# A change to a kernel

A Trainium2 kernel in raw Bass. Each change is traced through the code before it is run; then its result is given, and at the end why.

## The inputs

From the reference program:

~~~python
D_MODEL = 2048
BATCH = 1
SEQ = 256
DEPTH = 1
GRID_W = 64
MIX_WIDTH = D_MODEL
CONV_WIDTH = MIX_WIDTH // 2
NA_HEADS = 16
NA_HEAD_DIM = (MIX_WIDTH - CONV_WIDTH) // NA_HEADS
NA_WIDTH = NA_HEADS * NA_HEAD_DIM
CONV_KERNEL = 31
WIN_ROWS_MAX = 8
WIN_COLS = 16
D_FF = 4 * D_MODEL
IN_COLS = 2 * CONV_WIDTH + 3 * NA_WIDTH
RMS_EPS = 1e-6
LN_EPS = 1e-5
NEG_INF = -1e30
MLA_HEADS = 16
Q_LORA = 512
KV_LORA = 512
QK_NOPE = 128
QK_ROPE = 64
V_HEAD = 128
QK_HEAD = QK_NOPE + QK_ROPE
ROPE_THETA = 10000.0
Q_BLOCK = 128
SGU_WIDTH = D_MODEL
SGU_GROUPS = 8
SGU_GROUP_DIM = SGU_WIDTH // SGU_GROUPS
CHUNK = 128
PEER_HEADS = 8
N_KEYS = 128
N_EXPERTS = N_KEYS * N_KEYS
PEER_TOPK = 16
KEY_DIM = 128
TOKEN_BLOCK = 128
EPS = 1e-6
OFF_CQ = Q_LORA
OFF_CKV = OFF_CQ + KV_LORA
OFF_KPE = OFF_CKV + QK_ROPE
OFF_SGU = OFF_KPE + 2 * SGU_WIDTH
IN_COLS_2 = OFF_SGU + 2 * D_MODEL
_drawn_inputs = setup_inputs
def setup_inputs(seed=0):
    out = dict(first_inputs(seed))
    for name, value in second_inputs(seed + 1).items():
        if name != "x":
            out[name + "_2"] = value
    return out
def setup_inputs(seed=0):
    import zlib
    import numpy as np
    out = dict(_drawn_inputs(seed))
    spreads = {}
    factors = {'b_dw': 3.148,
     'conv_ln_b': 4.581,
     'rpb': 6.706,
     'g_norm1_2': 2.685,
     'g_q_a_2': 8.0,
     'g_kv_a_2': 5.564,
     'sgu_ln_g_2': 5.312,
     'sgu_ln_b_2': 26.381,
     'b_spatial_2': 3.853,
     'b_gate_2': 22.818,
     'g_norm2_2': 8.0}
    for name, (base, spread) in spreads.items():
        noise = np.random.default_rng([zlib.crc32(name.encode()), seed]).standard_normal(out[name].shape)
        drawn = base * np.exp(spread * noise) if base else spread * noise
        out[name] = __import__('jax').numpy.asarray(drawn.astype(out[name].dtype))
    for name, factor in factors.items():
        out[name] = (out[name] * factor).astype(out[name].dtype)
    return out
~~~

## The kernel

This version passes the check below. Parts that the changes do not touch are left out, as marked.

~~~python
from contextlib import ExitStack
import concourse.bass as bass
import numpy as np
from concourse import mybir
F32 = mybir.dt.float32
F32R = mybir.dt.float32r
I32 = mybir.dt.int32
U32 = mybir.dt.uint32
U8 = mybir.dt.uint8
ACT = mybir.ActivationFunctionType
ALU = mybir.AluOpType
AX = mybir.AxisListType
P = 128
T = 256
NH = T // P
D = 2048
# ... lines 17 to 29 left out
GROUPS, GD = 8, 256
PH, NKEYS, TOPK = 8, 128, 16
PICKS = PH * TOPK
RING = 4
KPE_W = 256
GR = 8
# ... lines 36 to 73 left out
class Core:
    def __init__(self, nc, ctx):
# ... lines 76 to 83 left out
        self.at = (nc.sbuf_base + 31) // 32 * 32
# ... lines 85 to 88 left out
        self.ring = sb("ring", [P, RING, 4, 512])
# ... lines 90 to 95 left out
        self.landed = [sem(f"slab_landed{i}") for i in range(RING)]
        self.high_ready = sem("high_ready")
        self.low_ready = sem("low_ready")
        self.slabs_used = sem("slabs_used")
# ... lines 100 to 103 left out
    def place(self, name, shape, dt=F32, at=None):
        at = self.at if at is None else self.arena + at
        size = 4 * int(np.prod(shape[1:]))
        self.at = at + (size + 31) // 32 * 32
        return self.nc.alloc_sbuf_tensor_at(name, shape, dt, offset=at)
    def scratch(self, at, *buffers):
        self.at = self.arena + at
# ... lines 111 to 113 left out
    def new(self, *names):
        self.stage += 1
        sems = [self.nc.alloc_semaphore(f"{n}_{self.stage}") for n in names]
        self.past += sems
        return sems
# ... lines 119 to 131 left out
    def load_slab(self, sp, dma, tile, i, first=False):
        if not first:
            sp.wait_ge(self.low_ready, (tile - 1) * (2 * RING) + (2 * i + 2))
        src = dma(i)
        if isinstance(src, tuple):
            for n in range(2):
                sp.dma_start(self.ring[:, i, :, n * T:(n + 1) * T], src[n]).then_inc(self.landed[i], 16)
            return
        sp.dma_start(self.ring[:, i, :, 0:src.shape[-1]], src).then_inc(self.landed[i], 16)
    def split_high(self, act, tile, i, w=512):
        act.wait_ge(self.landed[i], tile * 16 + (self.paired * 16 + 16))
        act.wait_ge(self.slabs_used, tile * RING + (i + 1))
        for two in (slice(0, 2), slice(2, 4)):
            self.nc.scalar.copy(self.wh[:, i % 2, two, 0:w], self.ring[:, i, two, 0:w]).then_inc(self.high_ready, 1)
    def split_high_part(self, act, tile, i, part):
        if part == 0:
            act.wait_ge(self.landed[i], tile * 16 + (self.paired * 16 + 16))
            act.wait_ge(self.slabs_used, tile * RING + (i + 1))
        two = slice(2 * part, 2 * part + 2)
        self.nc.scalar.copy(self.wh[:, i % 2, two], self.ring[:, i, two]).then_inc(self.high_ready, 1)
    def split_low(self, dve, tile, i, w=512):
        for part, two in enumerate((slice(0, 2), slice(2, 4))):
            dve.wait_ge(self.high_ready, tile * (2 * RING) + (2 * i + part + 1))
            self.nc.vector.tensor_tensor(self.wl[:, i % 2, two, 0:w], self.ring[:, i, two, 0:w],
                                         self.wh[:, i % 2, two, 0:w].bitcast(F32), ALU.subtract).then_inc(self.low_ready, 1)
    def multiply_slab(self, pe, tile, i, out, th, tl, chunk, start, stop, w=512, low_chunk=None):
        mm = self.nc.tensor.matmul
        low_chunk = chunk if low_chunk is None else low_chunk
        for k in range(4):
            if k % 2 == 0:
                pe.wait_ge(self.low_ready, tile * (2 * RING) + (2 * i + k // 2 + 1))
# ... lines 163 to 170 left out
        last.then_inc(self.slabs_used, 1)
def multiply_last_slab(core, pe, tile, i, out, th, tl, chunk, first_half_done):
    mm = core.nc.tensor.matmul
    for half in range(NH):
        for k in range(4):
            if half == 0 and k % 2 == 0:
                pe.wait_ge(core.low_ready, tile * (2 * RING) + (2 * i + k // 2 + 1))
# ... lines 178 to 183 left out
        last.then_inc(core.slabs_used if half else first_half_done, 1)
def tile_view(w, col, width=512):
    rows = w.rearrange("(s c p) n -> s p c n", c=4, p=P)
    def slab(i):
        return rows[i, :, :, bass.ds(col, width)]
# ... lines 189 to 201 left out
def dense(core, name, n, source, evacuate, nexts, w=512, dve_slab=None, before=None,
          act_tile=None, dve_tile=None, act_slab=None, pool_part=None, after_slab=None, pe_slab=None, block=None, p0=0):
    nc, base, outs = core.nc, core.tiles, core.outs
    split = core.ahead
    core.ahead = 1 if nexts is not None else 0
    next_w = nexts(0).shape[-1] if nexts is not None else 0
    def slabs(t):
# ... lines 209 to 212 left out
    with ExitStack() as local:
# ... lines 214 to 253 left out
        def _(act):
            def read_out(t, parity):
                act.wait_ge(core.slabs_used, (t + base) * RING + (RING + 2))
                for half in range(NH):
                    evacuate(act, t, half, core.ps[:, 2 * (parity ^ p0) + half, 0:w]).then_inc(core.outs_free, 1)
            def tile(t, parity):
                for i in range(RING):
                    if i in slabs(t):
# ... lines 262 to 266 left out
            else:
                for t in range(n):
                    for i in range(RING):
                        if i in slabs(t):
# ... lines 271 to 287 left out
        def _(dve):
            if dve_tile is not None or dve_slab is not None:
                for t in range(n):
                    for i in range(RING):
                        if i in slabs(t):
# ... lines 293 to 297 left out
            else:
                for i in slabs(0):
# ... lines 300 to 326 left out
def residual_tile_stage(core, block, branch, eps, gain_name, junk, nexts=None, evacuate=None, next_w=512):
    nc, base, outs, x = core.nc, core.tiles, core.outs, core.x
    core.ahead = 1
    ms, rf, tmp, parts, parts_x = (core.small[:, a:b] for a, b in ((0, 2), (2, 4), (4, 6), (16, 24), (24, 32)))
    steps, mean_ready, rooted, x_ready, x_turned, x_high, x_low, x_sums = core.new(
# ... lines 332 to 345 left out
    def _(pe):
# ... lines 347 to 358 left out
        def row_block(i, k, halves=range(NH)):
            pe.wait_ge(x_low, 4 * i + k + 5 if i else 4 * halves[0] + k + 1)
            if k % 2 == 0:
                pe.wait_ge(core.low_ready, base * (2 * RING) + (2 * i + k // 2 + 1))
# ... lines 363 to 369 left out
            if k == 3 and halves[-1] == NH - 1:
                last.then_inc(core.slabs_used, 1)
# ... lines 372 to 383 left out
    def _(act):
# ... lines 385 to 396 left out
        def squares(q):
            act.wait_ge(x_ready, 2 * q + 2)
            for half in range(NH):
                if q:
                    act.wait_ge(x_sums, 2 * q - 1 + half)
                nc.scalar.activation(junk[:, half, :], x[:, half, cols(q)], ACT.Square,
# ... lines 403 to 424 left out
        if evacuate is not None:
            act.wait_ge(core.slabs_used, base * RING + (RING + 2))
# ... lines 427 to 489 left out
def mlp_stage(core, block, w_up, w_down, gain_row, gains, total, gained, nexts, scratch, junk):
    nc, base, outs = core.nc, core.tiles - 1, core.outs - 1
# ... lines 492 to 495 left out
    done, core.ahead, LAST = RING + core.ahead, 1, QUARTERS - 1
    def up(q, n):
        return lambda i: up_rows[i, :, :, bass.ds(q * D + n * 512, 512)]
    def down(q, n):
        return lambda i: down_rows[q * 4 + i, :, :, n * 512:(n + 1) * 512]
    with ExitStack() as local:
        core.local = local
        cleared, squared, turned, f_high, f_low, gains_in, added, summed, scaled = core.new(
            "cleared", "squared", "turned", "f_high", "f_low", "gain_rows_in", "quarters_added", "squares_summed",
            "branch_scaled")
        first_half_done, last_read, last_squared = core.new("first_half_done", "last_tile_read", "last_tile_squared")
# ... lines 507 to 552 left out
        def _(act):
            def read_out(q, n):
                tile = q * (2 * NT) + (base + n)
                act.wait_ge(core.slabs_used, tile * RING + (RING + 2))
# ... lines 557 to 564 left out
            def square(n):
                act.wait_ge(core.outs_free, (LAST * (2 * NT) + outs + NT + n) * 2 + 6)
                for half in range(NH):
                    if n:
                        act.wait_ge(summed, 2 * n - 1 + half)
                    nc.scalar.activation(junk[:, half, :], total[:, half, n * 512:(n + 1) * 512], ACT.Square,
                                         accum_out=parts[:, 4 * half + n:4 * half + n + 1]).then_inc(summed, 1)
# ... lines 572 to 598 left out
        def _(dve):
            nc.vector.memset(core.small[:, 62:63], 0.0).then_inc(f_low, 2)
            def read_out(q, n):
                tile = q * (2 * NT) + (base + NT + n)
                dve.wait_ge(core.slabs_used, tile * RING + (RING + 2))
# ... lines 604 to 644 left out
    def last_square(act, half):
        act.wait_ge(last_read, half + 1)
        act.wait_ge(summed, 2 * NT - 2)
        nc.scalar.activation(junk[:, half, :], total[:, half, end], ACT.Square,
# ... lines 649 to 655 left out
    def read_second(dve):
        dve.wait_ge(core.slabs_used, last_tile * RING + (RING + 2))
# ... lines 658 to 670 left out
def load_biases(sp, rpb, bias, biases_in, n):
    row, k = n // ROWS, n % ROWS
    half, r = row // (P // GRID_W), row % (P // GRID_W)
    src = bass.AP(rpb.tensor, (WR - 1 + k - row) * (2 * WC - 1) + WC - GRID_W,
# ... lines 675 to 693 left out
        at = (0 if t < 4 else 2 * CW) + t % 4 * T
# ... lines 695 to 698 left out
def mixing_stage(core, block, ins, nexts, b):
    nc, base, outs, x = core.nc, core.tiles, core.outs, core.x
    w_in, w_out, rpb, gain_row = (ins[n][0] for n in ("w_in", "w_out", "rpb", "post_mix_g"))
    core.ahead = 1
    const_in, gain_rows_in, rows_in, taps_in, rows_turned, rows_copied, taps_turned, taps_copied = core.new(
        "const_in", "first_rows_in", "rows_in", "taps_in", "rows_turned", "rows_copied", "taps_turned", "taps_copied")
    table_in, = core.new("table_in")
    x_in = core.new(*[f"x_in_{q}" for q in range(4)])
    x_turned, x_high, x_low, x_sums, mean_ready, x_rooted, factored = core.new(
# ... lines 708 to 710 left out
    (upper_biases_in, lower_biases_in, windows_made, gates_ready, pads, ones_in, gated_turned, gated_laid, taps) = core.new(
        "upper_biases_in", "lower_biases_in", "windows_made", "gates_ready", "pads", "ones_in", "gated_turned", "gated_laid",
        "taps_done")
    (mean, centred, squared, var, var_in, rooted, normed, sig, affine, silu, c_high, c_low, stat_steps) = core.new(
        "mean", "centred", "squared", "var", "var_in", "rooted", "normed", "sigmoid", "affine", "silu_ready", "conv_high",
        "conv_low", "stat_steps")
    (qk_turned, qk_laid, scored, masked, exps, inverted, evened, evened_act, probs_turned, probs_laid, mixed, a_high, a_low) = core.new(
        "qk_turned", "qk_laid", "scored", "masks_and_peaks", "exps_ready", "inverted", "probs_even", "probs_even_by_act", "probs_turned",
        "probs_laid", "mixed", "attended_high", "attended_low")
    gains_in, summed, scaled = core.new("gain_rows_in", "squares_summed", "branch_scaled")
    first_half_done, last_squared = core.new("first_half_done", "last_tile_squared")
    first_taps, = core.new("first_taps")
# ... lines 723 to 731 left out
    def used(t):
        return core.slabs_used, base * RING + last_mixing_slab(t) + 3
# ... lines 734 to 745 left out
    def head_biases(h, half):
        m = b.bias[:, h, half]
        return bass.AP(m.tensor, m.offset + GRID_W - 1, [list(m.ap[0]), [GRID_W, ROWS], [-1, GRID_W]])
# ... lines 749 to 772 left out
    def _(pool):
# ... lines 774 to 780 left out
        for odd in range(2):
# ... lines 782 to 784 left out
            reach = bass.AP(reach.tensor, reach.offset + GRID_W - 1, [list(reach.ap[0]), [GRID_W, ROWS], [-1, GRID_W]])
# ... lines 786 to 792 left out
    def _(pe):
# ... lines 794 to 809 left out
        def first_slab(i):
            for k in range(4):
                pe.wait_ge(x_low, 4 * i + k + 1)
                if k % 2 == 0:
                    pe.wait_ge(core.low_ready, 2 * i + k // 2 + 1)
# ... lines 815 to 822 left out
            last.then_inc(core.slabs_used, 1)
# ... lines 824 to 890 left out
        for s in range(MIX_SLABS):
# ... lines 892 to 916 left out
            if s in laid_at:
                sum_conv(laid_at.index(s))
# ... lines 919 to 923 left out
    def _(act):
# ... lines 925 to 1015 left out
        def square(t, half):
            if t > IN_TILES or half == 0:
                act.wait_ge(summed, t - IN_TILES)
            n = 4 * half + t - IN_TILES
            return nc.scalar.activation(b.junk[:, half, :], bank(t, half), ACT.Square, accum_out=parts[:, n:n + 1])
        def sums(t):
# ... lines 1022 to 1024 left out
            square(t, 1).then_inc(summed, 1)
# ... lines 1026 to 1073 left out
    def _(dve):
# ... lines 1075 to 1094 left out
        nc.vector.memset(core.small[:, 8:9], 0.0).then_inc(core.slabs_used, 2)
# ... lines 1096 to 1170 left out
        def branch_scale(t):
# ... lines 1172 to 1175 left out
            dve.wait_ge(summed, t - IN_TILES + 1)
# ... lines 1177 to 1217 left out
    def last_square(act, half):
# ... lines 1219 to 1224 left out
        nc.scalar.activation(b.junk[:, half, :], bank(LAST_TILE, half), ACT.Square,
# ... lines 1226 to 1248 left out
def latent_hooks(core, lat, ch, cl, kr, cos, sin, positions, junk, few):
# ... lines 1250 to 1257 left out
    (pos_in, sums, mean_ready, rooted, done, scaled, turned, high, low, angles, tables, kr_ready, kr_turned,
     kr_read) = core.new(
        "pos_in", "sums_ready", "mean_ready", "rooted", "dve_done", "normed", "turned", "high", "low",
        "angles", "tables", "kr_ready", "kr_turned", "kr_read")
    squares, = core.scratch(junk, ("junk", [P, 4, LORA]))
# ... lines 1263 to 1361 left out
def latent_dense(core, block, source, ch, cl, q, kv, nexts, mix, cos, sin, t1_at, t2_at):
    nc, base, outs = core.nc, core.tiles, core.outs
    split, core.ahead = core.ahead, 1
    rotating, rotated = core.new("rotation_steps", "rotated")
# ... lines 1366 to 1385 left out
    def _(act):
        def read_out(s):
            act.wait_ge(core.slabs_used, base * RING + s + 3)
# ... lines 1389 to 1421 left out
def sgu_hooks(core, u, v, w, g_rows, b_rows, w_in, g_in, b_in, scratch):
    nc = core.nc
    outs = core.outs
    (turned, w_ready, sums, sums_dve, centred, mean_ready, rooted, done, scaled, normed, mixed, read) = core.new(
        "turned", "w_ready", "sums_by_act", "sums_by_dve", "centred", "mean_ready", "rooted", "dve_done",
        "scaled", "normed", "mixed", "read")
    wt, junk = core.scratch(scratch, ("w_spatial_t", [P, GROUPS, P]), ("junk", [P, D]))
# ... lines 1429 to 1450 left out
    def by_scalar(act, slab):
        if slab == 0:
            act.wait_ge(core.outs_free, outs * 2 + 4)
            nc.scalar.activation(junk[:], v[:, 0, :], ACT.Identity, accum_out=mean[:, 0:1]).then_inc(sums, 1)
        if slab in (2, 3):
            act.wait_ge(sums, slab - 1)
            act.wait_ge(centred, slab - 1)
            nc.scalar.activation(junk[:], v[:, slab - 2, :], ACT.Square, accum_out=ms[:, slab - 2:slab - 1]).then_inc(sums, 1)
# ... lines 1459 to 1509 left out
def gates_and_heads_stage(core, block, source, b_gate, q, kv, kr, rotated, masks, ob, nexts, scratch, few, z_th, z_tl):
    nc, base, outs = core.nc, core.tiles, core.outs
    split, core.ahead = core.ahead, 1
    n, tiles = 2 * D // 512, D // 512
    slabs = n * RING
# ... lines 1515 to 1518 left out
    with ExitStack() as local:
        core.local = local
        (b_in0, b_in1, opened, scaled, merged, stepped, qk_copied, qr_copied, masked, peaked, exps, probs_copied,
         inverted, normed, masks_made, z_turned, z_high, z_low) = core.new(
# ... lines 1523 to 1525 left out
        g, pieces, qk_t, qr_t, s, pt = core.scratch(
# ... lines 1527 to 1530 left out
        after = Named()
        after.z_low = z_low
# ... lines 1533 to 1554 left out
        def read_out_of(dve, t):
            dve.wait_ge(b_in[t % 2], t // 2 * 16 + 16)
            dve.wait_ge(core.slabs_used, (t + base) * RING + (RING + 2))
# ... lines 1558 to 1561 left out
            for half in range(NH):
                nc.vector.scalar_tensor_tensor(out=g[:, half, :], in0=core.ps[:, 2 * (t % 2) + half, :],
                                               scalar=core.factor[:, half:half + 1], in1=pieces[:, t % 2],
# ... lines 1565 to 1579 left out
        after.read_out_last = lambda dve: read_out_of(dve, n - 1)
        after.merge_last = lambda dve: merge_of(dve, n - 1)
        after.turn, after.high, after.low = turn_merged, high_merged, low_merged
# ... lines 1583 to 1587 left out
        def _(sp):
            def load_b(t):
                if t >= 2:
                    sp.wait_ge(core.outs_free, (t - 2 + outs) * 2 + 6)
                sp.dma_start(pieces[:, t % 2], b_gate[b_cols(t)].partition_broadcast(P)).then_inc(b_in[t % 2], 16)
            sp.wait_ge(core.slabs_used, base * RING + 2)
# ... lines 1594 to 1603 left out
        def _(pe):
# ... lines 1605 to 1640 left out
            for slab in range(slabs):
# ... lines 1642 to 1654 left out
        def _(act):
# ... lines 1656 to 1677 left out
            for slab in range(slabs + 1):
# ... lines 1679 to 1686 left out
        after.open_last = lambda act: open_gates_of(act, n - 1)
# ... lines 1688 to 1694 left out
        def _(dve):
# ... lines 1696 to 1713 left out
            for slab in range(slabs + 1):
# ... lines 1715 to 1727 left out
def best_keys(core, dve, step, u, sub, b):
# ... lines 1729 to 1734 left out
    step.all(*[v.max_index(b.best_at[:, s, 8:16], b.best[:, s, 8:16], b.rest[:, s, :]) for s in range(2)],
             v.tensor_tensor(b.cand[:].rearrange("p (a b) -> p a b", a=TOPK),
                             b.best[:, 0, :].unsqueeze(2).broadcast_to([P, TOPK, TOPK]),
                             b.best[:, 1, :].unsqueeze(1).broadcast_to([P, TOPK, TOPK]), ALU.add))
# ... lines 1739 to 1744 left out
    step.all(v.max_index(b.top_at[:, 8:16], top[:, 8:16], b.cand_rest[:]))
    step.all(v.tensor_scalar(b.place_u[:, 0, :], b.top_at[:], 4, None, ALU.logical_shift_right),
             v.tensor_scalar(b.place_u[:, 1, :], b.top_at[:], 15, None, ALU.bitwise_and))
    step.all(v.tensor_copy(b.place_f[:], b.place_u[:]))
def experts_of_pairs(core, dve, step, u, sub, b):
    v, wide = core.nc.vector, [P, TOPK, TOPK]
    hot = core.const[:, C_IOTA:C_IOTA + TOPK].unsqueeze(1).broadcast_to(wide)
    step.all(*[v.tensor_tensor(b.one_hot[:, s], hot, b.place_f[:, s, :].unsqueeze(2).broadcast_to(wide), ALU.is_equal)
               for s in range(2)])
    step.all(*[v.tensor_tensor(b.one_hot[:, s], b.one_hot[:, s], b.best_f[:, s, :].unsqueeze(1).broadcast_to(wide),
                               ALU.mult) for s in range(2)])
    where = slice(u * TOPK, (u + 1) * TOPK)
    step.all(*[v.tensor_reduce(b.keys_of[:, s, where], b.one_hot[:, s], AX.X, ALU.add) for s in range(2)])
    step.all(v.scalar_tensor_tensor(out=b.expert_f[:], in0=b.keys_of[:, 0, where], scalar=float(NKEYS),
                                    in1=b.keys_of[:, 1, where], op0=ALU.mult, op1=ALU.add))
    v.tensor_copy(b.index[:, where], b.expert_f[:]).then_inc(b.picked, 1)
class Named:
# ... lines 1762 to 1776 stand in the diff
    x, W = core.x, 512
    ms, tmp, parts = core.small[:, 0:2], core.small[:, 4:6], core.small[:, 16:24]
    def gain(c):
        return core.v("g_norm2_2", c)
    def source(t):
        return tile_view(w_out, t * W) if t < 4 else tile_view(w_queries, (t - 4) * W)
    with ExitStack() as local:
        core.local = local
        (gains_in, keys_in, x_kept, x_turned, x_high, x_low, x_sums, mean_ready, rooted, factored, keys_turned,
         keys_copied, scored, scores_out, h2_ready, steps) = core.new(
            "gains_in", "keys_in", "x_kept", "x_turned", "x_high", "x_low", "x_sums", "mean_ready", "rooted",
            "factor_steps", "keys_turned", "keys_copied", "scored", "scores_out", "h2_ready", "pick_steps")
# ... lines 1789 to 1794 stand in the diff
        def bank(c):
            return core.ps[:, 4 + c % 4, 0:T]
        @block.sync
        def _(sp):
            for t in range(1, 8):
                for i in range(RING):
                    core.load_slab(sp, source(t), base + t, i)
                if t == 4:
                    sp.wait_ge(core.slabs_used, (base + 4) * RING + 2)
                    sp.dma_start(p.gains[:], gain_rows.partition_broadcast(P)).then_inc(gains_in, 16)
                    sp.dma_start(p.keys[:], keys_in_dram).then_inc(keys_in, 16)
                if t == 5:
                    sp.wait_ge(core.outs_free, (3 + outs) * 2 + 6)
                    sp.dma_start(x_home.rearrange("(h p) d -> p h d", p=P), x[:]).then_inc(x_kept, 16)
        @block.tensor
        def _(pe):
            def turn_x(q):
                pe.wait_ge(core.outs_free, (q + outs) * 2 + 6)
# ... lines 1813 to 1826 left out
            def query_slab(t, i):
                for k in range(4):
                    if k % 2 == 0:
                        pe.wait_ge(core.low_ready, (base + t) * (2 * RING) + (2 * i + k // 2 + 1))
# ... lines 1831 to 1837 left out
                last.then_inc(core.slabs_used, 1)
# ... lines 1839 to 1874 left out
        def _(act):
# ... lines 1876 to 1892 left out
            def read_out(t):
                act.wait_ge(core.slabs_used, (t + 4 + base) * RING + (RING + 2))
# ... lines 1895 to 1913 left out
                if s == 2:
                    z.high(act, 2)
                if s in (7, 11, 15):
                    high((s - 7) // 4)
                    squares((s - 7) // 4)
                if s == 18:
                    high(3)
                if s == 19:
                    squares(3)
                if s == 20:
                    act.wait_ge(mean_ready, 1)
                    nc.scalar.activation(tmp, ms, ACT.Sqrt).then_inc(rooted, 1)
                    copy_keys()
                if s in (21, 25, 29):
                    read_out((s - 21) // 4)
                if s in (22, 26, 30):
                    copy_scores((s - 22) // 4)
            read_out(3)
# ... lines 1932 to 1944 stand in the diff
            def add(q):
                dve.wait_ge(core.slabs_used, (q + base) * RING + (RING + 2))
                nc.vector.tensor_tensor(x[:, :, cols(q)], core.ps[:, 2 * (q % 2):2 * (q % 2) + 2, :], x[:, :, cols(q)],
                                        ALU.add).then_inc(core.outs_free, 2)
            def low(q):
                for c in range(4 * q, 4 * q + 4):
                    dve.wait_ge(x_high, c + 1)
                    nc.vector.scalar_tensor_tensor(out=p.tl[:, c, :], in0=bank(c), scalar=gain(c),
                                                   in1=p.th[:, c, :].bitcast(F32), op0=ALU.mult,
                                                   op1=ALU.subtract).then_inc(x_low, 1)
            def norm_h2(half):
                dve.wait_ge(gains_in, 16)
                nc.vector.scalar_tensor_tensor(out=p.h2[:, half, :], in0=x[:, half, :],
                                               scalar=core.factor[:, half:half + 1], in1=p.gains[:],
                                               op0=ALU.mult, op1=ALU.mult).then_inc(h2_ready, 1)
            def pick(unit, part):
                dve.wait_ge(scores_out, 2 * (unit // 2) + 1)
                PICK_PARTS[part](core, dve, pick_step, unit, p.sub, p)
# ... lines 1963 to 1993 left out
def peer_stage(core, block, p, peer_u, peer_v, counts, gain, out):
    nc = core.nc
    UNITS, KB, SLOTS, HALF = NH * PH, 1024, 6, D // 2
    PIECE, WHOLE, SPLIT = 896, 640, 512
    SUMMED = WHOLE + SPLIT
    PARTS = ((0, WHOLE // 2), (WHOLE // 2, WHOLE // 2), (WHOLE, SPLIT))
    X_ADDED_BEFORE = 3 * NKEYS // 4
    v_rows = peer_v.rearrange("(a b) d -> a b d", a=NKEYS)
    v_pieces = peer_v.rearrange("e (c n) -> (e c) n", c=2)
    with ExitStack() as local:
        core.local = local
        (done, freed, shifted, exped, gelued, weighted, turned, columns, rows_hot, rows_one, hot_used, distant, read,
         iota_in, sums_in, x_back, gain_in, sums, mean_ready, rooted, normed, stored, final, piece_used,
         pieces_indexed, slab_used, quarters_turned, quarters_laid, rows_dotted) = core.new(
            "dve_done", "rows_used", "shifted", "exponentiated", "gelued", "weighted", "picks_turned",
            "columns_copied", "rows_hot", "rows_one", "hot_used", "distant", "spread_read", "iota_in",
            "sums_in", "x_back", "gain_in", "x_sums", "mean_ready", "rooted", "normed",
            "stored", "final_steps", "pieces_used", "pieces_indexed", "expert_slabs_used",
            "row_quarters_turned", "row_quarters_laid", "rows_dotted")
        distances_made, split_high, split_low = core.new("distances_made", "experts_high", "experts_low")
# ... lines 2014 to 2020 stand in the diff
        by_expert = place("by_expert", [P, NKEYS, P], at=-48 * KB)
        by_token = place("by_token", [P, P, NKEYS], at=16 * KB)
        apart_first = place("apart_first", [P, 32, 2, NKEYS], U8, at=40 * KB)
        apart_last = place("apart_last", [P, 16, 2, NKEYS], U8, at=48 * KB)
        apart_rest = place("apart_rest", [P, 80, 2, NKEYS], U8, at=52 * KB)
        junk = place("junk", [P, 2, D], at=16 * KB)
        row_hot = place("row_hot", [P, 8, NKEYS], at=80 * KB)
        col_hot = place("col_hot", [P, 8, NKEYS], at=84 * KB)
        turned_keys = place("turned_keys", [P, 2, P], at=90 * KB)
        turned_w = place("turned_weight", [P, P], at=91 * KB)[:]
        slabs = place("expert_slabs", [P, SLOTS, SUMMED], at=-112 * KB)
        summed = place("x_and_pieces", [P, NH, PIECE], at=-85 * KB)
        pieces = place("expert_pieces", [P, GR, PIECE], at=-78 * KB)
        w_split = place("weights_high_low", [P, 2, 2, NH, P], F32R, at=80 * KB)
        v_split = place("slab_high_low", [P, 2, 2, SPLIT], F32R, at=84 * KB)
        piece_at = (core.const[:, C_TRIL:C_TRIL + PICKS].bitcast(U32), place("piece_index", [P, PICKS], U32, at=92 * KB)[:])
        piece_f = (core.const[:, C_TRIL:C_TRIL + PICKS], place("piece_number", [P, PICKS], at=92 * KB)[:])
        gains = place("g_final_rows", [P, D], at=-32 * KB)
        result = place("result", [P, NH, D], at=-24 * KB)
        iota = core.const[:, C_NA:C_NA + NKEYS]
        weight = core.const[:, C_NA + NKEYS:C_NA + NKEYS + NH * PICKS]
        left = place("x_summed", [P, NH, SUMMED], at=-48 * KB)
        ms, rf, tmp, sums_of = core.small[:, 0:2], core.small[:, 2:4], core.small[:, 4:6], core.small[:, 16:24]
        rows_out = out.rearrange("(h p) d -> p h d", p=P)
        def half_of(half):
            return slice(half * PICKS, (half + 1) * PICKS)
        def token_of(place_in_order):
            return (P - 16 + place_in_order) % P
        def apart(t, n, which):
            z, t = (apart_first, t) if t < 32 else (apart_last, t - 112) if t >= 112 else (apart_rest, t - 32)
            return z[:, t:t + n, which, :]
        def experts_of(half, m):
            return by_token[:, :, m] if half else by_expert[:, m, :]
        by_order = []
        for n in range(UNITS * TOPK):
            by_order += [n] * (n not in PE_ROWS) + [n - PE_LAG] * (n - PE_LAG in PE_ROWS)
        def row_read(n):
            if n in PE_ROWS:
                return quarters_turned, 4 * (PE_ROWS.index(n) + 2)
            return freed, GR + by_order.index(n) + 1
        @block.sync
        def _(sp):
            sp.dma_start(iota, counts).then_inc(iota_in, 16)
            for m in range(SLOTS):
                sp.wait_ge(freed, NH * PICKS + (4 * SUMMED * (m + 1) - 1) // (4 * D) + 1)
                sp.dma_start(slabs[:, m], v_rows[:, m, PIECE:D]).then_inc(slab_in[m], 16)
            sp.wait_ge(freed, NH * PICKS + 5)
            sp.wait_ge(p.x_kept, 16)
            sp.dma_start(summed[:], rows_out[:, :, 0:PIECE]).then_inc(sums_in, 16)
            for m in range(SLOTS, NKEYS):
                sp.wait_ge(slab_used, m - SLOTS + 1)
                sp.dma_start(slabs[:, m % SLOTS], v_rows[:, m, PIECE:D]).then_inc(slab_in[m % SLOTS], 16)
                if m == NKEYS // 2:
                    sp.dma_start(left[:], rows_out[:, :, PIECE:D]).then_inc(x_back, 16)
                    sp.dma_start(gains[:], gain.partition_broadcast(P)).then_inc(gain_in, 16)
            for half in range(NH):
                for at, count in ((slice(PIECE, D), 3), (slice(0, PIECE), 4)):
                    sp.wait_ge(normed, 4 * half + count)
                    sp.dma_start(rows_out[:, half, at], result[:, half, at]).then_inc(stored, 16)
# ... lines 2080 to 2086 stand in the diff
                gather_row(nc, p, n, peer_u)
            pool.wait_ge(freed, NH * PICKS + GR)
            pool.wait_ge(pieces_indexed, NH)
            for n in range(UNITS * TOPK):
                if n >= GR:
                    pool.wait_ge(piece_used, n - GR + 1)
                nc.gpsimd.indirect_dma_start(
                    pieces[:, n % GR, :], None, v_pieces,
                    bass.IndirectOffsetOnAxis(ap=piece_at[n % NH][:, n // NH:n // NH + 1], axis=0)
                ).then_inc(piece_landed[n % GR], 16)
        @block.vector
        def _(dve):
            step, final_step = Steps(dve, done), Steps(dve, final)
            wide = p.total[:].unsqueeze(2).broadcast_to([P, PH, TOPK])
            def tops(half):
                return p.top[:, half * PH:(half + 1) * PH, :]
            def shift(half):
                step(nc.vector.tensor_copy(p.total[:], tops(half)[:, :, 0:1].rearrange("p g k -> p (g k)")))
# ... lines 2105 to 2110 left out
            def weigh(half):
                dve.wait_ge(gelued, half + 1)
                w = weight[:, half_of(half)].rearrange("p (g k) -> p g k", k=TOPK)
                nc.vector.tensor_tensor(w, w, tops(half), ALU.mult).then_inc(weighted, 1)
            def weighted_rows(at):
                dve.wait_ge(hot_used, P + at + 4)
                t = token_of(at)
                nc.vector.scalar_tensor_tensor(out=row_hot[:, at % 8:at % 8 + 4, :], in0=apart(t, 4, 0), scalar=0.0,
                                               in1=turned_w[:, t:t + 4].unsqueeze(2).broadcast_to([P, 4, NKEYS]),
                                               op0=ALU.is_equal, op1=ALU.mult).then_inc(rows_hot, 4)
            def index_pieces():
                step.all(*[nc.vector.scalar_tensor_tensor(out=piece_f[half], in0=p.keys_of[:, 0, half_of(half)], scalar=float(NKEYS),
                                                          in1=p.keys_of[:, 1, half_of(half)], op0=ALU.mult, op1=ALU.add)
                           for half in range(NH)])
                for half in range(NH):
                    nc.vector.tensor_scalar(piece_at[half], piece_f[half], 2.0, None, ALU.mult).then_inc(
                        pieces_indexed, 1)
            nc.vector.memset(core.small[:, 60:61], 0.0).then_inc(freed, GR)
            nc.vector.memset(core.small[:, 61:62], 0.0).then_inc(hot_used, 8)
            nc.vector.memset(core.small[:, 62:63], 0.0).then_inc(read, 2)
# ... lines 2131 to 2141 stand in the diff
                i, k = PE_ROWS.index(n), by_order.index(n)
                dve.wait_ge(rows_dotted, i + 1)
                dve.wait_ge(freed, k + GR - 1)
                nc.vector.tensor_tensor_reduce(out=junk[:, k % 2, 0:P], in0=core.ps[:, (7, 5)[i % 2], 0:P],
                                               in1=core.ident, scale=1.0, scalar=0.0, op0=ALU.mult, op1=ALU.add,
                                               accum_out=weight[:, n:n + 1]).then_inc(freed, 1)
            for u in range(UNITS):
                for j in range(TOPK):
                    n = u * TOPK + j
                    if n not in PE_ROWS:
                        dot(n)
                    if n - PE_LAG in PE_ROWS:
                        diagonal(n - PE_LAG)
                    k = n * parts_left // PICK_DOTS
                    if k < (n + 1) * parts_left // PICK_DOTS and k < parts_left:
                        PICK_PARTS[k % 3](core, dve, step, EARLY_UNITS + k // 3, p.sub, p)
                    if n in (4 * TOPK + 6, LATE_DOT + 1):
                        shift(u // PH)
                    if n in (5 * TOPK + 6, 15 * TOPK + 6):
# ... lines 2161 to 2168 left out
            def add_piece(n):
                dve.wait_ge(piece_landed[n % GR], n // GR * 16 + 16)
                if n >= NH:
                    dve.wait_ge(piece_used, n - NH + 1)
                half, c = n % NH, n % NH * PICKS + n // NH
                nc.vector.scalar_tensor_tensor(out=summed[:, half, :], in0=pieces[:, n % GR, :], scalar=weight[:, c:c + 1],
                                               in1=summed[:, half, :], op0=ALU.mult, op1=ALU.add).then_inc(piece_used, 1)
# ... lines 2176 to 2182 left out
            def low_parts(m):
# ... lines 2184 to 2188 left out
                nc.vector.tensor_tensor(v_split[:, m % 2, 1, :], slabs[:, m % SLOTS, WHOLE:],
                                        v_split[:, m % 2, 0, :].bitcast(F32), ALU.subtract).then_inc(split_low, 1)
            added = P // 8
            for m in range(NKEYS):
                low_parts(m)
                upto = P // 8 + (NH * PICKS - P // 8) * (m + 1) // NKEYS
# ... lines 2195 to 2198 left out
            for half in range(NH):
# ... lines 2200 to 2205 left out
                for side, at, n in [(core.ps[:, 3 * half + q, 0:n], PIECE + at, n) for q, (at, n) in enumerate(PARTS)] + [
                        (summed[:, half, :], 0, PIECE)]:
# ... lines 2208 to 2210 left out
        def _(pe):
# ... lines 2212 to 2229 left out
            def slab(m):
                pe.wait_ge(slab_in[m % SLOTS], m // SLOTS * 16 + 16)
                first, end = m == 0, m == NKEYS - 1
                for half in range(NH):
                    for q, (at, n) in enumerate(PARTS[:2]):
                        mm(core.ps[:, 3 * half + q, 0:n], experts_of(half, m), slabs[:, m % SLOTS, at:at + n],
# ... lines 2236 to 2239 left out
                    high, low = (w_split[:, m % 2, z, half, :] for z in range(2))
                    o = core.ps[:, 3 * half + 2, :]
                    mm(o, high, v_high, start=first, stop=False)
                    mm(o, high, v_low, start=False, stop=False)
                    last = mm(o, low, v_high, start=False, stop=end)
                    if half == NH - 1 or end:
                        last.then_inc(slab_used, 1)
            def add_x():
                pe.wait_ge(x_back, 16)
                for half in range(NH):
                    for q, (at, n) in enumerate(PARTS):
                        mm(core.ps[:, 3 * half + q, 0:n], core.ident, left[:, half, at:at + n], start=False, stop=False)
            def turn_row(src, banks_read):
                if banks_read:
                    pe.wait_ge(quarters_laid, banks_read)
                for c in range(DC):
                    last = nc.tensor.transpose(core.ps[:, c // 4, c % 4 * P:(c % 4 + 1) * P], src[:, c * P:(c + 1) * P], core.ident)
# ... lines 2257 to 2264 stand in the diff
                    if c % 4 == 0:
                        pe.wait_ge(quarters_laid, 4 * (i + 1) + c // 4 + 1)
                    last = mm(core.ps[:, (7, 5)[i % 2], 0:P], row_turned[:, c, :], h2_turned[:, c, :],
                              start=c == 0, stop=c == DC - 1)
                last.then_inc(rows_dotted, 1)
            pe.wait_ge(core.outs_free, (core.outs - 1) * 2 + 6)
            pe.wait_ge(p.scores_out, 2 * 4)
            pe.wait_ge(p.h2_ready, 1)
            turn_row(p.h2[:, 0, :], 0)
            for i, n in enumerate(PE_ROWS):
                dot_by_tensor(i, n)
            turn(0)
            with pe.Fori(0, P // 8) as g:
                for i in range(8):
                    spread(g, 0, i)
            turn(1)
            for r in range(P // 8):
# ... lines 2282 to 2289 left out
        def _(act):
            def hot_by_scalar(count, t, at):
                act.wait_ge(hot_used, t + (at + 4))
                for w in range(2):
                    for i in range(4):
                        n = at + i
                        nc.scalar.activation((row_hot, col_hot)[w][:, n % 8, :], iota, ACT.Abs, scale=-1.0,
                                             bias=turned_keys[:, w, bass.ds(t + n, 1)]).then_inc(distant, 1)
# ... lines 2298 to 2303 left out
                for i in range(4):
                    n = at + i
                    nc.scalar.activation(row_hot[:, n % 8, :], row_hot[:, n % 8, :], ACT.Copy,
                                         scale=turned_w[:, bass.ds(t + n, 1)]).then_inc(rows_hot, 1)
            def read_out(g, bank):
                act.wait_ge(hot_used, g * 8 + (bank * 4 + 12))
                nc.scalar.copy(by_expert[:, :, bass.ds(g * 8 + bank * 4, 4)],
# ... lines 2311 to 2323 left out
            def read_tokens(at):
                act.wait_ge(hot_used, P + at + 12)
                if at == 0:
                    act.wait_ge(freed, NH * PICKS + GR)
# ... lines 2328 to 2334 left out
            def gelu(half):
                act.wait_ge(freed, (half + 1) * PICKS + GR)
# ... lines 2337 to 2359 left out
            act.wait_ge(p.x_kept, 16)
# ... lines 2361 to 2384 left out
            for m in range(NKEYS):
                act.wait_ge(slab_in[m % SLOTS], m // SLOTS * 16 + 16)
# ... lines 2387 to 2390 left out
                nc.scalar.copy(v_split[:, m % 2, 0, :], slabs[:, m % SLOTS, WHOLE:]).then_inc(split_high, 1)
            nc.scalar.activation(core.small[:, 60:61], core.ident[:, 0:1], ACT.Sqrt).then_inc(distant, 1)
            for half in range(NH):
                act.wait_ge(slab_used, NKEYS + half)
                for q, (at, n) in enumerate(PARTS):
                    nc.scalar.activation(result[:, half, PIECE + at:PIECE + at + n], core.ps[:, 3 * half + q, 0:n], ACT.Square,
                                         accum_out=sums_of[:, 4 * half + q:4 * half + q + 1]).then_inc(sums, 1)
            for half in range(NH):
                act.wait_ge(piece_used, NH * PICKS - NH + half + 1)
                nc.scalar.activation(result[:, half, 0:PIECE], summed[:, half, :], ACT.Square,
# ... lines 2401 to 2404 left out
def build(nc, ins, out):
    with ExitStack() as ctx:
        core = Core(nc, ctx)
        KB = 1024
        place = core.place
# ... lines 2410 to 2431 left out
        m.junk = junk = place("square_junk", [P, NH, 512], at=80 * KB)
# ... lines 2433 to 2435 left out
        def scale_to(dst, func=ACT.Copy):
            def evacuate(act, t, half, psum):
                return nc.scalar.activation(dst[:, half, bass.ds(t * 512, psum.shape[-1])], psum, func,
# ... lines 2439 to 2443 left out
        residual_tile_stage(core, block, branch, 1e-6, "pre_mlp_g", junk)
# ... lines 2445 to 2447 left out
        branch = mlp_stage(core, block, w_up, w_down, ins["post_mlp_g"][0], mlp_gain, total, mlp, tile_view(w_in2, 0), 0, junk)
        KPE, Z0 = 2 * LORA, 2 * LORA + ROPE
        lat = place("latents", [P, NH, 2 * LORA + ROPE], at=64 * KB)
        residual_tile_stage(core, block, branch, 1e-6, "g_norm1_2", junk, tile_view(w_in2, LORA),
# ... lines 2452 to 2463 left out
        sgu_in = core.new("w_spatial_in", "ln_g_in", "ln_b_in")
# ... lines 2465 to 2484 left out
        dense(core, "z_u", 4, lambda t: tile_view(w_in2, t * 512 + Z0), scale_to(z_u, ACT.Gelu_apprx_tanh),
              source(0), act_slab=by_scalar, dve_slab=by_vector, pe_slab=by_tensor, block=block)
        kv = place("kv", [P, NH, HEADS * 2 * NOPE], at=16 * KB)
        q = place("q", [P, NH, HEADS * QK], at=48 * KB)
        gate_at = Z0 + 2 * D
        def gate_source(t):
            return tile_view(w_in2, gate_at + t % 4 * 512 + (D if t < 4 else 0))
        rotated = latent_dense(core, block, source, ch, cl, q, kv, gate_source(0), mix, cos, sin, 72 * KB, 91 * KB)
        causal3 = place("causal_masks", [P, 3 * P], at=90 * KB + 512)
        z_th = place("merged_turned_high", [P, DC, T], F32R, at=48 * KB)
        z_tl = (place("merged_turned_low_a", [P, DC // 2, T], F32R, at=64 * KB),
                place("merged_turned_low_b", [P, DC // 2, T], F32R, at=81 * KB))
        after = gates_and_heads_stage(core, block, gate_source, ins["b_gate_2"][0], q, kv, kr, rotated, causal3[:], z_u,
                                      tile_view(w_out2, 0), 73 * KB, 92 * KB, z_th, z_tl)
        p = Named()
        p.th = place("x_turned_high", [P, DC, T], F32R, at=0)
        p.tl = place("x_turned_low", [P, DC, T], F32R, at=16 * KB)
        p.keys = place("keys", [P, 2 * PH, P], at=-32 * KB)
# ... lines 2503 to 2508 stand in the diff
            ("best_at", [P, 2, TOPK], U32), ("rest", [P, 2, NKEYS]), ("cand", [P, TOPK * TOPK]),
            ("cand_rest", [P, TOPK * TOPK]), ("best_f", [P, 2, TOPK]), ("top", [P, NH * PH, TOPK]),
            ("top_at", [P, TOPK], U32), ("place_u", [P, 2, TOPK], U32), ("place_f", [P, 2, TOPK]),
            ("one_hot", [P, 2, TOPK, TOPK]), ("expert_f", [P, TOPK]), ("index", [P, NH * PICKS], U32),
            ("total", [P, PH])))
        p.squares = place("squares", [P, 2, 512], at=44 * KB)
        p.sub = place("key_scores", [P, NH, 2 * PH, NKEYS], at=48 * KB)
        p.h2 = place("h2", [P, NH, D], at=64 * KB)
        p.gains = place("g_norm2_rows", [P, D], at=80 * KB)
        p.keys_of = place("keys_of", [P, 2, NH * PICKS], at=88 * KB)
        out_and_queries_stage(core, block, w_out2, w_peer_q, ins["g_norm2_2"][0],
                              ins["peer_keys_2"][0].rearrange("h s n k -> n (h s) k"), out[0],
                              ins["peer_u_2"][0], p, after, z_th, z_tl)
        peer_stage(core, block, p, ins["peer_u_2"][0], ins["peer_v_2"][0], ins["shape_constants"][:, C_IOTA:C_IOTA + NKEYS],
                   ins["g_final_2"], out[0])
_INS = ["x", "w_in", "w_dw", "b_dw", "conv_ln_g", "conv_ln_b", "rpb", "w_out", "w_up", "w_down", "pre_mix_g",
        "post_mix_g", "pre_mlp_g", "post_mlp_g", "positions_2", "g_norm1_2", "w_in_2", "g_q_a_2", "w_uq_2",
        "g_kv_a_2", "w_ukv_2", "sgu_ln_g_2", "sgu_ln_b_2", "w_spatial_2", "b_spatial_2", "b_gate_2", "w_out_2",
# ... lines 2527 to 2549 left out
~~~

## The check

Each version is built for the chip and then run in the instruction-level simulator with its race detector on. The run must end, and the outputs must be finite and agree with the reference within bounds. A version can fail by a data race, a semaphore race, a deadlock, NaN or inf, wrong values, a read of memory that it has not written, or a refusal by the build. The simulator fills memory that was never written with NaN and refuses most reads of bytes that still belong to an earlier tile.

## Change 1, to the kernel above

~~~diff
--- before.py
+++ after.py
@@ -1762,15 +1762,21 @@
     pass
 PICK_PARTS = (best_keys, best_pairs, experts_of_pairs)
 EARLY_UNITS = 4
-PICK_DOTS = 128
+PICK_DOTS = 160
+EARLY_ROWS = 4
 LATE_DOT = 232
 PE_ROWS = tuple(range(4, 119, 3))
 EXPONENTS_BEHIND = 24
 PE_LAG = 7
+def row_place(p, n):
+    return p.early_rows[n] if n < EARLY_ROWS else p.rows[:, (n - EARLY_ROWS) % GR, :]
+def row_landed(p, n):
+    k = n - EARLY_ROWS
+    return (p.early_landed[n], 16) if k < 0 else (p.landed[k % GR], k // GR * 16 + 16)
 def gather_row(nc, p, n, peer_u):
     nc.gpsimd.indirect_dma_start(
-        p.rows[:, n % GR, :], None, peer_u, bass.IndirectOffsetOnAxis(ap=p.index[:, n:n + 1], axis=0)
-    ).then_inc(p.landed[n % GR], 16)
+        row_place(p, n), None, peer_u, bass.IndirectOffsetOnAxis(ap=p.index[:, n:n + 1], axis=0)
+    ).then_inc(row_landed(p, n)[0], 16)
 def out_and_queries_stage(core, block, w_out, w_queries, gain_rows, keys_in_dram, x_home, peer_u, p, z, z_th, z_tl):
     nc, base, outs = core.nc, core.tiles, core.outs
     split, core.ahead = core.ahead, 0
@@ -1789,6 +1795,7 @@
         p.x_kept, p.h2_ready = x_kept, h2_ready
         p.picked, = core.new("unit_picked")
         p.landed = core.new(*[f"row_landed{i}" for i in range(GR)])
+        p.early_landed = core.new(*[f"early_row_landed{i}" for i in range(EARLY_ROWS)])
         p.scores_out = scores_out
         def cols(q):
             return slice(q * W, (q + 1) * W)
@@ -1932,13 +1939,17 @@
             copy_scores(3)
         @block.gpsimd
         def _(pool):
+            pool.wait_ge(h2_ready, NH)
+            pool.wait_ge(x_kept, 16)
             pool.wait_ge(p.picked, 1)
-            for n in range(GR):
-                if n < RING:
-                    pool.wait_ge(core.low_ready, (base + 7) * (2 * RING) + (2 * n + 2))
+            for n in range(EARLY_ROWS):
+                gather_row(nc, p, n, peer_u)
+            for i in range(GR):
+                if i < RING:
+                    pool.wait_ge(core.low_ready, (base + 7) * (2 * RING) + (2 * i + 2))
                 else:
-                    pool.wait_ge(core.slabs_used, (base + 7) * RING + (RING + 1 + n % 2))
-                gather_row(nc, p, n, peer_u)
+                    pool.wait_ge(core.slabs_used, (base + 7) * RING + (RING + 1 + i % 2))
+                gather_row(nc, p, EARLY_ROWS + i, peer_u)
         @block.vector
         def _(dve):
             step, pick_step = Steps(dve, factored), Steps(dve, steps)
@@ -2014,7 +2025,6 @@
         cols_hot = core.new("cols_hot_low", "cols_hot_high")
         slab_in = core.new(*[f"expert_slab_in{i}" for i in range(SLOTS)])
         piece_landed = core.new(*[f"piece_landed{i}" for i in range(GR)])
-        landed, rows = p.landed, p.rows
         place = core.place
         h2_turned = place("h2_turned", [P, DC, P], at=0)
         row_turned = place("row_turned", [P, DC, P], at=8 * KB)
@@ -2080,7 +2090,7 @@
             sp.wait_ge(stored, 16 * 2 * NH)
         @block.gpsimd
         def _(pool):
-            for n in range(GR, UNITS * TOPK):
+            for n in range(EARLY_ROWS + GR, UNITS * TOPK):
                 if n % TOPK == 0:
                     pool.wait_ge(p.picked, n // TOPK + 1)
                 pool.wait_ge(*row_read(n - GR))
@@ -2131,11 +2141,11 @@
             dve.wait_ge(p.scores_out, 2 * 4)
             parts_left = 3 * (UNITS - EARLY_UNITS)
             def dot(n):
-                dve.wait_ge(landed[n % GR], n // GR * 16 + 16)
+                dve.wait_ge(*row_landed(p, n))
                 k = by_order.index(n)
                 if k:
                     dve.wait_ge(freed, k + GR - 1)
-                nc.vector.tensor_tensor_reduce(out=junk[:, k % 2, :], in0=rows[:, n % GR, :], in1=p.h2[:, n // PICKS, :],
+                nc.vector.tensor_tensor_reduce(out=junk[:, k % 2, :], in0=row_place(p, n), in1=p.h2[:, n // PICKS, :],
                                                scale=1.0, scalar=0.0, op0=ALU.mult, op1=ALU.add,
                                                accum_out=weight[:, n:n + 1]).then_inc(freed, 1)
             def diagonal(n):
@@ -2257,8 +2267,8 @@
                     if c % 4 == 3:
                         last.then_inc(quarters_turned, 1)
             def dot_by_tensor(i, n):
-                pe.wait_ge(landed[n % GR], n // GR * 16 + 16)
-                turn_row(rows[:, n % GR, :], 4 * i + 4)
+                pe.wait_ge(*row_landed(p, n))
+                turn_row(row_place(p, n), 4 * i + 4)
                 if i >= 2:
                     pe.wait_ge(freed, GR + by_order.index(PE_ROWS[i - 2]) + 1)
                 for c in range(DC):
@@ -2503,6 +2513,9 @@
         p.keys_t = place("keys_turned", [P, 2 * PH, P], at=-24 * KB)
         p.queries_t = place("peer_queries_turned", [P, 2, 4, T], at=-8 * KB)
         p.rows = place("expert_rows", [P, GR, D], at=-112 * KB)
+        in_x = place("early_rows_in_x", [P, NH, D], at=-48 * KB)
+        p.early_rows = (place("early_row_by_keys", [P, D], at=-16 * KB)[:], in_x[:, 0, :], in_x[:, 1, :],
+                        place("early_row_in_gains", [P, D], at=80 * KB)[:])
         p.best = place("best", [P, 2, TOPK], at=32 * KB)
         (p.best_at, p.rest, p.cand, p.cand_rest, p.best_f, p.top, p.top_at, p.place_u, p.place_f, p.one_hot, p.expert_f,
          p.index, p.total) = (place(*b) for b in (
~~~

### Trace

1. The hunks in order.
   - Constants: `PICK_DOTS` goes from 128 to 160. `EARLY_ROWS = 4`, `row_place` and `row_landed` are new, and `gather_row` goes through them.
   - Out stage: four semaphores `early_row_landed0..3`.
   - Pool block of that stage: waits on `h2_ready` 2, `x_kept` 16 and `picked` 1, then gathers 0..3, then gathers 4..11 into ring slots.
   - Peer stage: the aliases `landed, rows` go; the pool loop starts at 12; `dot` and `dot_by_tensor` use the helpers.
   - Build: three new buffers, 8 KB at -16 KB, 16 KB at -48 KB, 8 KB at 80 KB.

2. Slot arithmetic. For n >= 4, k = n-4: row 4 is slot 0 with landed value 16, row 11 slot 7 with 16, row 12 slot 0 with 32, row 255 has k = 251, slot 3, value 31*16+16 = 512. Each `landed[s]` gets one increment of 16 per trip in that order. Rows 0..3 each have a semaphore of their own at 16. Reader and gatherer call the same two helpers, so place and count agree.

3. Does a gather overwrite an unread slot? Gather 12 uses slot 0, last held by row 4. The loop waits `row_read(n - GR)` = `row_read(4)`, and 4 is in `PE_ROWS` (4, 7, 10, ...), so it waits `quarters_turned` >= 4*(0+2). Gather 13 waits on row 5 through `freed`. Gather 255 waits on row 247, whose k = 243 is also slot 3. The distance stays eight, and rows 0..3 are never replaced by a gather, so needing no wait for them is consistent.

4. First use of ring slots. `p.rows` slot i is 8 KB at -112 KB + 8i. Ring slab i is 4*512*4 = 8 KB. The old waits were indexed by n = slot; the new ones use i = slot: `low_ready` for 2*i+2 when i < 4, and `RING + 1 + i % 2` on `slabs_used` for 4..7. Slot and wait remain paired; only the row number moved by 4.

5. Index readiness. Gathers 0..11 all belong to unit 0 (16 picks), covered by `pool.wait_ge(p.picked, 1)`. Gathers 12..15 follow on the same queue. At n = 16 the loop waits `picked` 2. Starting at 12 skips no multiple of 16 except 0, whose wait was already made.

6. New bytes in x: -48 to -32 KB. Assuming core.x is there, as the name says, who still reads x? The store to `x_home` is closed by `pool.wait_ge(x_kept, 16)`, the full DMA count. `norm_h2` on VectorE reads `x[:, half, :]` for two halves, each incrementing `h2_ready` by 1; the wait for NH = 2 takes both. ScalarE `squares` feeds the mean, the root and the factor that `norm_h2` uses. PE's transposes of x feed `p.th`/`p.tl`, which feed every query and hence the scores behind `picked`. All readers precede the gather.

7. New bytes at 80 to 88 KB. `p.gains` is [P, 2048] fp32 = 8 KB, read by `norm_h2` only among printed lines; `h2_ready` 2 closes it. `keys_of` begins at 88 KB, so no overlap. The earlier `z_tl` second half (81 to 89 KB) fed the w_out tiles whose sums are in x before `norm_h2`.

8. New bytes at -16 to -8 KB. `keys` spans -32 to -24, `keys_t` 16*128*4 = 8 KB spans -24 to -16, `queries_t` 2*4*256*4 = 8 KB spans -8 to 0. The gap is exactly 8 KB. What held it in earlier stages is in lines left out; anything feeding the merged branch was consumed before x was summed, hence before `h2_ready`. No printed line writes or reads the gap in this stage.

9. Later overwriting of early rows. `by_expert` (-48 to 16 KB) covers rows 0..2; `row_hot`/`col_hot` (80 to 88 KB) cover row 3. Both follow `turn(0)` on PE, which is after all of `dot_by_tensor`. Its last row, i = 38, waits `freed` for the diagonal of `PE_ROWS[36]` = 112, and VectorE reached that after dots 0..3 had completed, since `dot` waits on `freed` k+GR-1 in turn. `gains` and `result` in the peer stage come later still. `junk` at 16 to 32 KB and `h2_turned` at 0 do not touch them.

10. `PICK_DOTS` 160. `parts_left` = 36. Part k runs at the first n with (n+1)*36//160 > k: k = 2 (unit 4) at n = 13, k = 11 (unit 7) at n = 53, k = 35 (unit 15) at n = 159. The slope is below 1, so no part is skipped. Does `shift(0)` at n = 70 find units 0..7 done? Yes, 53 < 70. `shift(1)` is at 233, after 159. Gather 64 needs unit 4, issued at 13; gather 240 needs unit 15, issued at 159; no cycle. The picking scratch within 32 to 40 KB and `p.sub` at 48 to 64 KB serve picks that now run until n = 159, where before it was 127. `junk` ends at 32 KB; `by_token` and `apart_*` serve half 1's spreading, after `turn(1)` has turned half 1's keys, which needs all 16 units picked and so n = 159 past. The exact lines of that turn and the place of `index_pieces` are left out.

11. Deadlock over the new pool waits? `x_kept` comes from SP, whose store waits on `outs_free` behind its earlier slab loads; `h2_ready` from VectorE in the out stage, whose printed code waits on `gains_in`. None of these depends on the pool. Later gathers wait on no more than before, as step 3 shows. The PE lag pattern keeps its eight-row window.

12. Build. `place` with explicit `at` moves `self.at`, but `p.best` with `at=32 * KB` follows before the unnamed-offset list, so that list is unmoved. `early_rows` entries are [P, D] fp32 APs, legal for the gather from the pool queue and for VectorE. No printed line still names `landed` or `rows`. Four more semaphores count against the 256 on the core, of which some are reserved; visible `core.new` names come to roughly 215, plus the core's own, and whether past ones are reused is in left-out lines.

13. Weighing. No printed line yields a fault. The riskiest access is the gather into x's and the gains' bytes, closed by `pool.wait_ge(h2_ready, NH)` and `pool.wait_ge(x_kept, 16)`. What remains is the semaphore total and the earlier tenant of -16 KB. The forecast is a pass.

Verdict before the run: it passes the check (chance of passing: 82 in 100).

### Result

The version failed with a data race.

~~~text
RaceCondition: Single-core race (core 0)
WRITE(expert_slabs_15698) without proper synchronization with prior op WRITE(expert_rows_13547) that updates row_landed0_22 to 512, but this WRITE only waited on row_landed0_22 >= 496 since its last clear or decrement (1 increments before that are not counted). Both are SDMA packets (numbered per (queue, engine) ring, over the whole run, in the order their producers registered them): prior is packets on SWDGE queue 0 (qPoolDynamic) engines 0,1,2,3,4,5,6,7,8,9,10,11,12,13,14,15 (#252 on engine 0); current is packets on HWDGE queue of SP (qSPDynamicHW) engines 0,1,2,3,4,5,6,7,8,9,10,11,12,13,14, [cut]
Prior Instruction I-16961 :  PL DMACopy out=[dt.float32@expert_rows_13547_set:[[16384, 128], [1, 2048]]] in=[dt.float32@in_peer_u_2_set:[[2048, 16384], [1, 2048]], dt.uint32@index_13563_set+252:[[256, 128], [1, 1]], R[Pool_last_index_16959]] queue=qPoolDynamic mode=Copy oob_is_err=True cce_op=AluOpType.bypass single_packet=False ant_dge_precooked=False  update:S[row_landed0_22]+=16
Current Instruction I-15712 :  SP DMACopy wait:S[rows_used_24]>=257 out=[dt.float32@expert_slabs_15698_set:[[6912, 128], [1, 1152]]] in=[dt.float32@in_peer_v_2_set+896:[[262144, 128], [1, 1152]]] queue=qSPDynamicHW mode=Copy oob_is_err=True cce_op=AluOpType.bypass single_packet=False ant_dge_precooked=True  update:S[expert_slab_in0_27]+=16
~~~

## Trying a fix

SP's `slabs[:, 0]` load waits `freed` (`rows_used_24`) >= 257 and writes over ring slot 0 while the gather that takes `row_landed0_22` to 512 may still be landing. With `(n - EARLY_ROWS) % GR` that gather is row 252 (index offset 252; 248 // 8 * 16 + 16 = 512). `freed` starts at 8, so 257 proves only dots 0..248, hence the 496 of row 244. The message's engine list is cut. Slots 0..3 now end with rows 252..255, read at `freed` 261..264; SP kept the old counts. The six slabs end in slot 3, so each wait needs `EARLY_ROWS` more. `summed`, from -85 KB, spans slots 3 and 4, so its own 261 should be 264. Mending these waits keeps the early gathers.

~~~diff
--- before.py
+++ after.py
@@ -2073,7 +2073,7 @@
             sp.dma_start(iota, counts).then_inc(iota_in, 16)
             for m in range(SLOTS):
-                sp.wait_ge(freed, NH * PICKS + (4 * SUMMED * (m + 1) - 1) // (4 * D) + 1)
+                sp.wait_ge(freed, NH * PICKS + EARLY_ROWS + (4 * SUMMED * (m + 1) - 1) // (4 * D) + 1)
                 sp.dma_start(slabs[:, m], v_rows[:, m, PIECE:D]).then_inc(slab_in[m], 16)
-            sp.wait_ge(freed, NH * PICKS + 5)
+            sp.wait_ge(freed, NH * PICKS + GR)
             sp.wait_ge(p.x_kept, 16)
             sp.dma_start(summed[:], rows_out[:, :, 0:PIECE]).then_inc(sums_in, 16)
~~~

The slab waits become 261, 262, 262, 263, 263 and 264, each the count after the last read of the highest slot touched. `freed` ends at 8 + 256 = 264, so all are reachable, and no dot depends on a slab. The pieces already wait for 264. No space or semaphore is added. What remains is a fault hidden in the later slab and piece phase or in left-out lines; the printed later readers use unchanged counts, so a pass is likely. Chance of passing: 90 in 100.

The patched version passed the check.

The run confirms that the raised counts close the fault in the simulator; the patched version was not run on a chip. The patch cures it: each slab load waits for the last reader of the highest slot it touches. Each slab load now waits for four dots more than in the kernel before the change. No run tested the `summed` hunk alone, and in this patch the sixth slab's wait, earlier on the same queue, already requires 264.

## Why change 1 failed

A buffer laid over a ring must wait for the last reader of each slot it covers, and `row_place` decides which row that is. Before the change `n % GR` put rows 248..255 in slots 0..7 in order, so a wait of 256 + slot + 1 on `freed` was exactly the last read of that slot. The shift by `EARLY_ROWS` turned that order and left the waits alone.

A chip could be harmed too. The gather and the slab load run on different queues, and the Trainium skill's page "DMA: Bandwidth & Descriptors" says that nothing orders DMAs across the engines and that the ordering a kernel has is the completion semaphore. The slab may overwrite a row before its dot, or the late gather may land on the slab.

The trace in hindsight. Step 3 asked only whether a later gather overwrites a slot: "Gather 255 waits on row 247". That is right, but the next tenants of the slots were never asked about. Step 9, on later overwriting, covered only rows 0..3. No step visited `slabs = place("expert_slabs", [P, SLOTS, SUMMED], at=-112 * KB)` or its wait in SP's first loop, which the change leaves alone and which are printed.

Step 2 already had row 255 in slot 3. Carrying that on to the waits would have shown the fault.

Step 13's "No printed line yields a fault" does not hold, and its list of what remains names only the semaphore total and the earlier tenant of -16 KB. Step 11's remark that later gathers wait on no more than before was sound, but it concerned deadlock and not reuse. The patched version keeps the shifted slots and raises only the counts that depended on the old order.

To carry over. When a change shifts which item sits in which ring slot, recompute the last occupant of every slot, and check it against the unchanged waits of any buffer later placed over the ring.
